# A change to a kernel

A Trainium2 kernel in Tile. Each change is traced through the code before it is run; then its result is given, and at the end why.

## The inputs

From the reference program:

~~~python
D_MODEL = 1024
BATCH = 1
SEQ = 512
DEPTH = 1
HEAD_DIM = 64
N_MOBA_HEADS = 6
N_SB_HEADS = 6
N_MEM_HEADS = 4
MOBA_WIDTH = N_MOBA_HEADS * HEAD_DIM
SB_WIDTH = N_SB_HEADS * HEAD_DIM
MEM_WIDTH = N_MEM_HEADS * HEAD_DIM
N_MEM = 256
MOBA_BLOCK = 256
MOBA_TOPK = 3
MOBA_QCHUNK = 64
SB_QBLOCK = 128
N_BUCKETS = 32
MAX_DISTANCE = 128
N_GROUPS = 4
EXPERTS_PER_GROUP = 8
N_EXPERTS = N_GROUPS * EXPERTS_PER_GROUP
EXPERT_TOPK = 2
D_EXPERT = 512
MOE_BLOCK = 256
N_BRANCH = 3
PROJ_WIDTH = 3 * MOBA_WIDTH + 3 * SB_WIDTH + MEM_WIDTH + N_BRANCH * D_MODEL
DEEPNORM_ALPHA = (2.0 * DEPTH) ** 0.25
DEEPNORM_BETA = (8.0 * DEPTH) ** -0.25
LN_EPS = 1e-5
NEG = -1e30
kernel_name = "hybrid_moba_stickbreak_memxattn_hiermoe_deepnorm"
_drawn_inputs = setup_inputs
def setup_inputs(seed: int = 0) -> dict:
    key = jax.random.key(seed)
    ks = jax.random.split(key, 20)
    f32 = jnp.float32
    L, D = DEPTH, D_MODEL
    def nrm(k, shape, scale):
        return jax.random.normal(k, shape, f32) * scale
    return {
        "x": nrm(ks[0], (BATCH, SEQ, D), 1.0),
        "mem": nrm(ks[1], (BATCH, N_MEM, D), 1.0),
        "w_in": nrm(ks[2], (L, D, PROJ_WIDTH), D ** -0.5),
        "w_mem_kv": nrm(ks[3], (L, D, 2 * MEM_WIDTH), D ** -0.5),
        "rel_bias": nrm(ks[4], (N_BUCKETS, N_MOBA_HEADS), 0.5),
        "w_br_moba": nrm(ks[5], (L, MOBA_WIDTH, D), MOBA_WIDTH ** -0.5),
        "w_br_sb": nrm(ks[6], (L, SB_WIDTH, D), SB_WIDTH ** -0.5),
        "w_br_mem": nrm(ks[7], (L, MEM_WIDTH, D), MEM_WIDTH ** -0.5),
        "w_out": nrm(ks[8], (L, D, D), D ** -0.5 * DEEPNORM_BETA),
        "ln1_g": 1.0 + nrm(ks[9], (L, D), 0.02),
        "ln1_b": nrm(ks[10], (L, D), 0.02),
        "w_router_group": nrm(ks[11], (L, D, N_GROUPS), D ** -0.5),
        "b_router_group": nrm(ks[12], (L, N_GROUPS), 0.01),
        "w_router_expert": nrm(ks[13], (L, D, N_EXPERTS), D ** -0.5),
        "b_router_expert": nrm(ks[14], (L, N_EXPERTS), 0.01),
        "w_gate": nrm(ks[15], (L, N_EXPERTS, D, D_EXPERT), D ** -0.5),
        "w_up": nrm(ks[16], (L, N_EXPERTS, D, D_EXPERT), D ** -0.5),
        "w_down": nrm(ks[17], (L, N_EXPERTS, D_EXPERT, D), D_EXPERT ** -0.5 * DEEPNORM_BETA),
        "ln2_g": 1.0 + nrm(ks[18], (L, D), 0.02),
        "ln2_b": nrm(ks[19], (L, D), 0.02),
    }
def setup_inputs(seed=0):
    import zlib
    import numpy as np
    out = dict(_drawn_inputs(seed))
    spreads = {}
    factors = {'b_router_group': 7.592, 'b_router_expert': 7.561, 'ln2_g': 2.913, 'ln2_b': 2.842}
    for name, (base, spread) in spreads.items():
        noise = np.random.default_rng([zlib.crc32(name.encode()), seed]).standard_normal(out[name].shape)
        drawn = base * np.exp(spread * noise) if base else spread * noise
        out[name] = __import__('jax').numpy.asarray(drawn.astype(out[name].dtype))
    for name, factor in factors.items():
        out[name] = (out[name] * factor).astype(out[name].dtype)
    return out
~~~

## The kernel

This version passes the check below. Parts that the changes do not touch are left out, as marked.

~~~python
import math
from contextlib import ExitStack
import numpy as np
import concourse.bass as bass
import concourse.tile as tile
from concourse import mybir
from concourse._compat import with_exitstack
from concourse.masks import make_identity
F32 = mybir.dt.float32
F32R = mybir.dt.float32r
BF16 = mybir.dt.bfloat16
I32 = mybir.dt.int32
# ... lines 13 to 16 left out
PSUM = bass.MemoryType.PSUM
DRAM = bass.MemoryType.DRAM
P = 128
S = 512
D = 1024
KT = D // P
TT = S // P
NE = 32
FE = 512
ALPHA = 2.0 ** 0.25
EPS = 1e-5
NEG = -1e30
N_EARLY = 7
WB, LOOK = 2, 1
F_M, F_A, F_B = 3.9, 3.9, 3.9
# ... lines 32 to 42 stand in the diff
OUT = ((0, 0), (0, 1), (1, 0), (1, 1), (2, 0), (3, 0), (2, 1), (3, 1))
ORDER = "G0 G1 T0 G2 L0 T1 G30 L1 R0 G31 A0 T2 L2 T3 R1 L3 R2 A1 R3 A2 A3"
@with_exitstack
def layer(ctx, tc, xT, xn, memT, w_qk, w_v, w_mk, w_mv, w_g, w_o, rb, oh, ln, wr, br,
          we, cst, out):
    nc = tc.nc
    ve, sc, pe, gp = nc.vector, nc.scalar, nc.tensor, nc.gpsimd
    def pool(name, bufs=1, space=None, side=None, waits=None):
        kw = dict(name=name, bufs=bufs)
        if waits is not None:
            kw["reuse_waits"] = waits
        if space is not None:
            kw["space"] = space
        if side is not None:
# ... lines 57 to 59 left out
    ident = cpool.tile([P, P], F32, name="ident")
    make_identity(nc, ident)
    sc.preload_act_table_set("natural_log_exp_and_others")
# ... lines 63 to 69 left out
    ps = pstk.enter_context(pool("ps1", space=PSUM))
# ... lines 71 to 75 left out
    xh = xp.tile([P, KT, S], F32R, name="xh")
    xl = xp.tile([P, KT, S], F32R, name="xl")
    yh = yp.tile([P, KT, S], F32R, name="yh")
    yl = yp.tile([P, KT, S], F32R, name="yl")
# ... lines 80 to 82 left out
    ve.tensor_copy(identb, ident)
    maskb = cpool.tile([P, P], BF16, name="maskb")
    def split(dst_h, dst_l, src, eng=None):
        if eng is ve:
            ve.tensor_copy(dst_h, src)
        else:
            sc.copy(dst_h, src)
        (gp if eng is gp else ve).tensor_tensor(out=dst_l, in0=src, in1=dst_h.bitcast(F32), op=ALU.subtract)
    def bank(tag):
        return ps.tile([P, 512], F32, name=tag, tag=tag, bufs={"pj": 3, "z": 4, "y": 1}[tag])
    def wload(src, cols=1024, keep=None, parts=1):
        raw = wp.tile([P, 1024], F32, name="wraw", tag="wraw", bufs=3)
        if keep is not None:
# ... lines 96 to 99 left out
        for i in range(parts):
            r = slice(i * cols // parts, (i + 1) * cols // parts)
            jobs.last = nc.sync.dma_start(raw[:, r], src[:, r])
            split(h[:, r], l[:, r], raw[:, r], None if keep is None else gp)
        return h, l
    def mm3(o, pairs, start=True, stop=True):
        n = len(pairs)
        for i, (lh, ll, rh, rl) in enumerate(pairs):
# ... lines 108 to 110 left out
    class Jobs:
        def __init__(self):
            self.jobs, self.pos, self.gen, self.loaded = [], 0, None, {}
        def add(self, name, src, body, cols=1024):
            self.jobs.append((name, src, cols, body))
# ... lines 116 to 118 left out
        def step(self):
            if self.pos >= len(self.jobs):
                return None
            if self.gen is None:
# ... lines 123 to 131 left out
        def fill(self, us):
            while us > 0:
                c = self.step()
                if c is None:
                    return
                us -= c
        def finish(self, name):
            last = max(i for i, j in enumerate(self.jobs) if j[0] == name)
            while self.pos <= last:
                self.step()
    jobs = Jobs()
    def proj_T(rhs_h, rhs_l, n, done):
        def body(w):
            o = bank("pj")
            for k in range(0, KT, 2):
                mm3(o[:, :n], [(w[0][:, j * P:(j + 1) * P], w[1][:, j * P:(j + 1) * P], rhs_h[:, j, :], rhs_l[:, j, :])
                               for j in (k, k + 1)], start=k == 0, stop=k == KT - 2)
# ... lines 149 to 151 left out
    def put_q(res):
        def done(o):
            for a in range(2):
                qh = ap.tile([P, S], F32R, name="qh", tag="qh", bufs=4)
                ql = ap.tile([P, S], F32R, name="ql", tag="ql", bufs=4)
                own, oth = H[a], H[1 - a]
                sc.mul(qh[own], o[own], 0.125)
                ve.scalar_tensor_tensor(out=ql[own], in0=o[own], scalar=0.125, in1=qh[own].bitcast(F32),
                                        op0=ALU.mult, op1=ALU.subtract)
                ve.tensor_copy(qh[oth], qh[own].bitcast(F32))
                ve.tensor_copy(ql[oth], ql[own].bitcast(F32))
                res.append((qh, ql))
        return done
    def put_k(res, n=S, dst=None):
        def done(o):
            for a in range(2):
                kk = ap.tile([P, S], F32R, name="kk", tag="kk", bufs=4) if dst is None else dst[a]
                sc.copy(kk[H[a], :n], o[H[a], :n])
                res.append(kk)
            for a in range(2):
                own, oth = H[a], H[1 - a]
                ve.tensor_tensor(out=res[a][oth, :n], in0=o[own, :n], in1=res[a][own, :n].bitcast(F32), op=ALU.subtract)
        return done
    def add_v(name, first, v):
        acc = {}
        def chunk(s, c):
            def body(w):
                for t in (2 * s, 2 * s + 1):
# ... lines 180 to 185 left out
                    if c == 3:
                        sc.copy(v[:, t, :], acc[t][:, :384])
# ... lines 188 to 192 left out
    def put_y(i, yps):
        sc.copy(yh[:, i, :], yps)
        ve.tensor_tensor(out=yl[:, i, :], in0=yps, in1=yh[:, i, :].bitcast(F32), op=ALU.subtract)
    last_exp = [None]
    class Soft:
        def __init__(self, q, k, v, vcol, ytile, i, bias):
            self.q, self.k, self.v, self.vcol, self.ytile, self.i, self.bias = q, k, v, vcol, ytile, i, bias
            self.w = 256 if bias is None else (i + 1) * P
        def scores(self):
# ... lines 202 to 204 left out
            for a in range(2):
# ... lines 206 to 210 left out
                src = o[:, :w]
                if self.bias is not None:
                    ve.tensor_tensor(out=s_[:, :w], in0=src, in1=self.bias[a][:, :w][:, ::-1], op=ALU.add)
                    src = s_[:, :w]
# ... lines 215 to 219 left out
        def turn(self):
            w = self.w
            self.pT = []
            for a in range(2):
                tp = bank("z")
                for j in range(w // P):
                    pe.transpose(tp[:, j * P:(j + 1) * P], self.p[a][:, j * P:(j + 1) * P], ident)
                pT = ap.tile([P, 512], F32, name="pT", tag="pT", bufs=6)
                sc.copy(pT[:, :w], tp[:, :w])
                self.pT.append(pT)
# ... lines 230 to 294 left out
    for c in range(2):
        raw = mp.tile([P, 1024], F32, name="mraw", tag="mraw", bufs=2)
        n = FIRST[c]
        for i in range(0, 4, 4 // n):
            ks, r = slice(4 * c + i, 4 * c + i + 4 // n), slice(i * 256, (i + 4 // n) * 256)
            nc.sync.dma_start(raw[:, r], memT[:, c * 1024 + i * 256:c * 1024 + (i + 4 // n) * 256])
            split(mh[:, ks, :], ml[:, ks, :], raw[:, r].rearrange("p (k t) -> p k t", t=256))
# ... lines 302 to 305 left out
    for k2 in range(4):
# ... lines 307 to 310 left out
        split(xh[:, 2 * k2:2 * k2 + 2, :], xl[:, 2 * k2:2 * k2 + 2, :], raw.rearrange("p (k t) -> p k t", t=S),
              None if k2 % 2 else gp)
    jobs.finish("mem")
# ... lines 314 to 325 left out
    def add_gate(n):
        def done(o):
            t = gpool.tile([P, S], F32, name="gt", tag="gt", bufs=N_EARLY)
            after(sc.activation(out=t, in_=o, func=AF.Sigmoid), last_exp[0])
# ... lines 330 to 344 left out
    def bias():
        ve.memset(rbt[32:33, :], 1.0)
        sc.dma_start(rbt[0:32, :], rb)
        sc.dma_start(oht, oh)
# ... lines 349 to 351 left out
        sc.dma_start(scr, vrow)
        sc.dma_start(bh[:, :, 0:256], bass.AP(scr.tensor, scr.offset, [[1, P], [384, 6], [1, 256]]))
        sc.dma_start(far, scr[:, 382:383].rearrange("h c -> c h").to_broadcast([P, 6]))
        gp.tensor_copy(bh[:, :, 256:512], far.unsqueeze(2).to_broadcast([P, 6, 256]))
# ... lines 356 to 364 left out
    jobs.finish("qm0")
    for pr in range(2):
        jobs.finish(f"qm{pr}")
# ... lines 368 to 371 left out
    for pr in range(3):
        jobs.finish(f"a{pr}")
        if pr == 0:
            jobs.finish("va")
        for i in range(TT):
            advance(Soft(qa[pr], ka[pr], va, 128 * pr, pr, i, (bh[:, 2 * pr, :], bh[:, 2 * pr + 1, :])), F_A)
    for pr in range(3):
        jobs.finish(f"b{pr}")
        if pr == 0:
            jobs.finish("vb")
# ... lines 382 to 388 left out
    x1 = x1pool.tile([P, TT, D], F32, name="x1")
    ring2 = ctx.enter_context(pool("ring2", bufs=RB, side="right", waits="tile"))
# ... lines 391 to 395 left out
    def add_branch(ct):
        def body(w):
            acc = gpool.tile([P, S], F32, name="macc", tag="macc", bufs=1)
            tmp = gpool.tile([P, S], F32, name="mtmp", tag="mtmp", bufs=1)
            for b, ks in enumerate((range(0, 3), range(3, 6), range(6, 8))):
                g = gts[3 * ct + b]
# ... lines 402 to 404 left out
                if b == 0:
                    ve.tensor_tensor(out=acc, in0=o, in1=g, op=ALU.mult)
                else:
                    ve.tensor_tensor(out=tmp, in0=o, in1=g, op=ALU.mult)
                    ve.tensor_tensor(out=acc, in0=acc, in1=tmp, op=ALU.add)
                yield 1.8
            p = mpool if ct < 6 else wo2[0]
            mg[ct] = (p.tile([P, S], F32R, name="mgh", tag="mgh", bufs=2),
                      p.tile([P, S], F32R, name="mgl", tag="mgl", bufs=2))
            split(mg[ct][0], mg[ct][1], acc)
        jobs.add(f"br{ct}", w_g[4 * ct + 3], body)
    def add_out(ct):
        def body(w):
            mh_, ml_ = mg[ct]
            for t in range(TT):
                ts = slice(t * P, (t + 1) * P)
                for c in range(2):
                    r = slice(c * 512, (c + 1) * 512)
                    o = bank("z")
                    mm3(o, [(mh_[:, ts], ml_[:, ts], w[0][:, r], w[1][:, r])])
                    if ct == 0:
                        ve.scalar_tensor_tensor(out=x1[:, t, r], in0=x1[:, t, r], scalar=ALPHA, in1=o,
                                                op0=ALU.mult, op1=ALU.add)
# ... lines 428 to 430 left out
        jobs.add(f"o{ct}", w_o[ct], body)
    g = N_EARLY
    for ct in range(6):
        while g < 3 * ct + 3:
            add_gate(g)
            g += 1
        add_branch(ct)
        if 0 < ct < 5:
            add_out(ct - 1)
# ... lines 440 to 446 left out
    def ring():
        k = nring[0] % (RA + RB + RC + RD)
        nring[0] += 1
        if k < RB:
            return ring2.tile([P, HALF], F32, name="r2", tag="r2")
        if k < RA + RB:
            return ring1.tile([P, HALF], F32, name="r1", tag="r1")
        if k < RA + RB + RC:
            return ring3.tile([P, HALF], F32, name="r3", tag="r3")
        return ring4.tile([P, HALF], F32, name="r4", tag="r4")
    def fetch(e, j, c, t=None):
        t = ring() if t is None else t
        if isinstance(e, int):
            cuts = (0, HALF // 2, HALF) if (e, j, c) == (NE - 1, 2, 1) else (0, HALF)
            for a, b in zip(cuts, cuts[1:]):
                after(nc.sync.dma_start(t[:, a:b], we[e, j, :, c * HALF + a:c * HALF + b]), lastw[0])
        else:
# ... lines 464 to 474 stand in the diff
    brt = op.tile([P, 40], F32, name="brt")
    for ct in range(6):
        jobs.finish(f"br{ct}")
        if ct == 3:
            lastw[0] = jobs.last
            for i in range(2):
                after(nc.sync.dma_start(lnb[:, i, :], ln[i:i + 1, :].to_broadcast([P, D])), lastw[0])
            after(nc.sync.dma_start(wrt, wr), lastw[0])
# ... lines 483 to 489 stand in the diff
    wo2[0] = ostk.enter_context(pool("wo2", side="right", waits="tile"))
    wo = [wload(w_o[k], keep=wo2[0]) for k in (4, 5, 6, 7)]
    jobs.finish("br7")
    lastw[0] = jobs.last
    pstk.close()
    ps = ctx.enter_context(pool("ps2", space=PSUM, waits="tile"))
    def bank3(tag):
        return ps.tile([P, 512], F32, name=tag, tag=tag, bufs={"gu": 2, "dn": 2, "xgp": 1, "ht": 1, "cb": 2}[tag])
    half = cpool.tile([P, 1], F32, name="half")
    ve.memset(half, -0.5)
    rw = op.tile([P, TT, 96], F32, name="rw")
    sm = op.tile([P, TT, 8], F32, name="sm")
    def norm(t, sm, gb, sp):
        v, x = sm[:, t, :], x1[:, t, :]
        ve.tensor_scalar(out=v[:, 2:3], in0=v[:, 0:1], scalar1=v[:, 1:2], scalar2=-1.0 / D, op0=ALU.add, op1=ALU.mult)
        sq = sp.tile([P, D], BF16, name="sq", tag="sq", bufs=1)
        sc.activation(out=sq, in_=x, func=AF.Square, bias=v[:, 2:3], accum_out=v[:, 3:4])
        ve.tensor_scalar(out=v[:, 4:5], in0=v[:, 3:4], scalar1=1.0 / D, scalar2=EPS, op0=ALU.mult, op1=ALU.add)
        gp.tensor_tensor(out=v[:, 5:6], in0=v[:, 4:5], in1=half, op=ALU.pow)
        for i in range(2):
            h = slice(i * 512, (i + 1) * 512)
            ve.scalar_tensor_tensor(out=x[:, h], in0=x[:, h], scalar=v[:, 2:3], in1=gb[:, 0, h],
                                    op0=ALU.add, op1=ALU.mult)
        for i in range(2):
            h = slice(i * 512, (i + 1) * 512)
            ve.scalar_tensor_tensor(out=x[:, h], in0=x[:, h], scalar=v[:, 5:6], in1=gb[:, 1, h],
                                    op0=ALU.mult, op1=ALU.add)
    wstk.close()
    ring1 = ctx.enter_context(pool("ring1", bufs=RA, waits="tile"))
    xbp = ctx.enter_context(pool("xb", waits="tile"))
    rpool = ctx.enter_context(pool("rout", waits="tile"))
    gpool2 = ctx.enter_context(pool("slots", waits="tile"))
    cs = rpool.tile([P, CW], F32, name="cs")
# ... lines 523 to 533 stand in the diff
    tok1, npair, lim, tile0 = cs[:, 128:132], cs[:, 132:148], cs[:, 148:180], cs[:, 180:184]
    trib = rpool.tile([P, P], BF16, name="trib")
    oneb = rpool.tile([P, P], BF16, name="oneb")
    ve.tensor_copy(trib, cs2[:, 0:128])
    ve.memset(oneb, 1.0)
    e64b = rpool.tile([P, NE], BF16, name="e64b")
    ve.tensor_copy(e64b, cs2[:, 128:160])
    gmx = rpool.tile([P, TT, 16, 3], F32, name="gmx")
    d0 = rpool.tile([P, TT, 2, 16], F32, name="d0")
    ab = rpool.tile([P, TT, NE], BF16, name="ab")
    wk = rpool.tile([P, TT, 2, 2], F32, name="wk")
    oh2 = rpool.tile([P, TT, 2, NE], F32, name="oh2")
    dst = rpool.tile([P, TT, 2], F32, name="dst")
    i32 = i128[:, 0:NE]
    def turn_x(t):
        xts = []
        for c in range(2):
            tp = bank3("gu")
            xt = op.tile([P, 4, P], F32, name="xt", tag="xt", bufs=XTB)
            for j in range(4):
                k = 4 * c + j
                pe.transpose(tp[:, j * P:(j + 1) * P], x1[:, t, k * P:(k + 1) * P], ident)
            sc.copy(xt.rearrange("p k t -> p (k t)"), tp)
            xts.append(xt)
        return xts
    def route(t, xts):
        lp = bank3("cb")[:, 0:40]
        for k in range(KT):
            pe.matmul(lp, xts[k // 4][:, k % 4, :], wrt[:, k * 40:(k + 1) * 40], start=k == 0, stop=k == KT - 1)
# ... lines 563 to 566 left out
        ve.tensor_tensor(out=lg, in0=lp, in1=brt, op=ALU.add)
        ve.max(mg, lg[:, 0:8])
        ve.max_index(ix[:, 0:8], mg, lg[:, 0:8])
        ve.tensor_scalar(out=pen, in0=i128[:, 0:4], scalar1=ix[:, 0:1], scalar2=NEG, op0=ALU.not_equal, op1=ALU.mult)
        ve.tensor_tensor(out=lm.rearrange("p (g e) -> p g e", e=8), in0=lg[:, 8:40].rearrange("p (g e) -> p g e", e=8),
                         in1=pen.unsqueeze(2).to_broadcast([P, 4, 8]), op=ALU.add)
        ve.max(m8, lm)
        ve.max_index(ix[:, 8:16], m8, lm)
        ve.tensor_scalar(out=a0, in0=i32, scalar1=ix[:, 8:9], scalar2=None, op0=ALU.is_equal)
        ve.scalar_tensor_tensor(out=ab[:, t, :], in0=i32, scalar=ix[:, 9:10], in1=a0, op0=ALU.is_equal, op1=ALU.add)
        ve.tensor_scalar(out=a1, in0=i32, scalar1=ix[:, 9:10], scalar2=None, op0=ALU.is_equal)
    def rank(t):
        w = rw[:, t, :]
        a0, a1 = oh2[:, t, 0, :], oh2[:, t, 1, :]
        cp = bank3("ht")[:, 0:NE]
# ... lines 582 to 586 left out
        ve.tensor_tensor(out=c2, in0=cp, in1=lim, op=ALU.is_gt)
        ve.scalar_tensor_tensor(out=c2, in0=c2, scalar=BIG, in1=cp, op0=ALU.mult, op1=ALU.add)
        junk = op.tile([P, NE], F32, name="junk", tag="junk", bufs=1)
        for j, a in enumerate((a0, a1)):
            ve.scalar_tensor_tensor(out=junk, in0=a, scalar=1.0, in1=c2, op0=ALU.mult, op1=ALU.mult,
                                    accum_out=dst[:, t, j:j + 1])
    last_act = [None]
    for t in range(TT):
        ve.tensor_copy(wk[:, t, :, 1], tok1[:, t:t + 1].to_broadcast([P, 2]))
        ve.tensor_copy(gmx[:, t, :, 2], tok1[:, t:t + 1].to_broadcast([P, 16]))
    def settle():
        lg, mg, m8 = rw[:, :, 0:4], rw[:, :, 72:80], rw[:, :, 80:88]
        q = op.tile([P, TT, 8], F32, name="rq")
        ve.tensor_tensor(out=q[:, :, 0:4], in0=lg, in1=mg[:, :, 0:1].to_broadcast([P, TT, 4]), op=ALU.subtract)
        ve.tensor_tensor(out=q[:, :, 4], in0=m8[:, :, 1], in1=m8[:, :, 0], op=ALU.subtract)
        last_act[0] = sc.activation(out=q[:, :, 0:5], in_=q[:, :, 0:5], func=AF.Exp)
        ve.tensor_reduce(out=q[:, :, 5], in_=q[:, :, 0:4], axis=AX.X, op=ALU.add)
        ve.scalar_tensor_tensor(out=q[:, :, 5], in0=q[:, :, 4], scalar=1.0, in1=q[:, :, 5], op0=ALU.add, op1=ALU.mult)
        ve.reciprocal(out=wk[:, :, 0, 0], in_=q[:, :, 5])
        ve.tensor_tensor(out=wk[:, :, 1, 0], in0=wk[:, :, 0, 0], in1=q[:, :, 4], op=ALU.mult)
        g2 = op.tile([P, 2 * TT, 2, NE], F32, name="g2", tag="sq", bufs=1)[:, 0:TT]
        ve.tensor_tensor(out=g2.rearrange("p t j e -> p (t j) e"), in0=oh2.rearrange("p t j e -> p (t j) e"),
                         in1=wk.rearrange("p t j c -> p (t j) c")[:, :, 0:1].to_broadcast([P, 2 * TT, NE]), op=ALU.mult)
        ve.tensor_tensor(out=gmx[:, :, :, 0:2], in0=g2[:, :, 0, :].rearrange("p t (a b) -> p t a b", b=2),
                         in1=g2[:, :, 1, :].rearrange("p t (a b) -> p t a b", b=2), op=ALU.add)
        ve.tensor_tensor(out=d0.rearrange("p t j a -> p (t j) a"),
                         in0=dst.rearrange("p t j -> p (t j)").unsqueeze(2).to_broadcast([P, 2 * TT, 16]),
                         in1=npair.unsqueeze(1).to_broadcast([P, 2 * TT, 16]), op=ALU.add)
    class Pair:
        def __init__(self, p):
            self.p, self.y_h, self.y_l = p, [None, None], [None, None]
        def start(self):
            if self.p < 2:
                self.sel = gpool2.tile([P, TT, P], F32, name="sel", tag="sel", bufs=2)
            else:
                self.sel = gpool2.tile([P, 2 * TT, P], BF16, name="sel", tag="sel", bufs=2)[:, 0:TT, :]
            self.xg = gpool2.tile([P, KT, P], F32, name="xg", tag="xg", bufs=2)
        def select(self, t, d=None):
            if d is None:
# ... lines 626 to 630 left out
        def gather(self, c, bank="xgp"):
            o = bank3(bank)
            for j in range(4):
                k = 4 * c + j
                if self.p < 2:
                    srcs = [(x1[:, t, k * P:(k + 1) * P], self.sel[:, t, :]) for t in range(TT)]
                else:
                    srcs = [(xb[0][:, i, t, k * P:(k + 1) * P], self.sel[:, t, :]) for t in range(TT) for i in range(3)]
                for i, (a, b) in enumerate(srcs):
                    pe.matmul(o[:, j * P:(j + 1) * P], a, b, start=i == 0, stop=i == len(srcs) - 1)
            sc.copy(self.xg[:, 4 * c:4 * c + 4, :], o.rearrange("p (k t) -> p k t", t=P))
        def info(self):
            sp = bank3("ht")
            for t in range(TT):
                if self.p < 2:
                    pe.matmul(sp[:, 0:3], self.sel[:, t, :], gmx[:, t, self.p, :], start=t == 0, stop=t == TT - 1)
                else:
                    for i in range(3):
                        pe.matmul(sp[:, 0:3], self.sel[:, t, :], gmb[0][:, i, t, self.p, :], start=t + i == 0,
# ... lines 650 to 657 stand in the diff
            spot = self.si[0:n, 4:8]
            ve.tensor_tensor(out=spot, in0=self.si[0:n, 2:3].to_broadcast([n, TT]), in1=tile0[0:n], op=ALU.subtract)
            ve.tensor_tensor(out=self.sT[0:n].rearrange("p (t i) -> p t i", i=P), op=ALU.is_equal,
                             in0=spot.unsqueeze(2).to_broadcast([n, TT, P]),
                             in1=i128[0:n].unsqueeze(1).to_broadcast([n, TT, P]))
        def room(self, c, dt=F32R):
# ... lines 664 to 675 stand in the diff
                    o = bank3(banks[c])
                    r = slice(c * 512, (c + 1) * 512)
                    sT = self.sT[0:n, t * P:(t + 1) * P]
                    if self.y_h[c] is None:
                        pe.matmul(o, sT.bitcast(F32), self.y_l[c][0:n], start=True, stop=True)
                    else:
                        pe.matmul(o, sT, self.y_h[c][0:n], start=True, stop=False)
                        pe.matmul(o, sT, self.y_l[c][0:n], start=False, stop=True)
                    if sums is None:
                        ve.tensor_tensor(out=x1[:, t, r], in0=x1[:, t, r], in1=o, op=ALU.add)
                    else:
                        ve.scalar_tensor_tensor(out=x1[:, t, r], in0=x1[:, t, r], scalar=1.0, in1=o, op0=ALU.mult,
                                                op1=ALU.add, accum_out=sums[:, t, c:c + 1])
    xb = [None]
    def split3(c):
        r = slice(c * 512, (c + 1) * 512)
        for t in range(TT):
            d = late[0].tile([P, 512], F32, name="r3", tag=("sT", "sq")[t % 2], bufs=1)
            b = [xb[0][:, i, t, r] for i in range(3)]
            sc.copy(b[0], x1[:, t, r])
            ve.tensor_tensor(out=d, in0=x1[:, t, r], in1=b[0], op=ALU.subtract)
            sc.copy(b[1], d)
            ve.tensor_tensor(out=b[2], in0=d, in1=b[1], op=ALU.subtract)
    def split_gates():
        gmb[0] = g = late[0].tile([P, 3, TT, 16, 3], BF16, name="gmb")
        f = lambda a: a.rearrange("p t a c -> p (t a c)")
        r = late[0].tile([P, TT * 48], F32, name="gr", tag="sq", bufs=1)
        ve.tensor_copy(f(g[:, 0]), f(gmx))
        ve.tensor_tensor(out=r, in0=f(gmx), in1=f(g[:, 0]), op=ALU.subtract)
        ve.tensor_copy(f(g[:, 1]), r)
        ve.tensor_tensor(out=f(g[:, 2]), in0=r, in1=f(g[:, 1]), op=ALU.subtract)
    late, gmb = [None], [None]
    pairs = [Pair(p) for p in range(16)]
    pairs[0].start()
    first = []
    def project(t, cols=(0, 1)):
        ts = slice(t * P, (t + 1) * P)
        os_ = [bank3("dn") for c in cols]
        for ks in (range(3), range(3, 4)):
            for c, o in zip(cols, os_):
                r = slice(c * 512, (c + 1) * 512)
                mm3(o, [(mg[4 + k][0][:, ts], mg[4 + k][1][:, ts], wo[k][0][:, r], wo[k][1][:, r]) for k in ks],
                    start=ks[0] == 0, stop=ks[0] == 3)
        for c, o in zip(cols, os_):
            r = slice(c * 512, (c + 1) * 512)
            ve.scalar_tensor_tensor(out=x1[:, t, r], in0=x1[:, t, r], scalar=1.0, in1=o, op0=ALU.mult, op1=ALU.add,
# ... lines 722 to 724 left out
    def gather0(t):
        for k in range(KT):
            pe.matmul(first[k // 4][:, k % 4 * P:k % 4 * P + P], x1[:, t, k * P:(k + 1) * P], pairs[0].sel[:, t, :],
                      start=t == 0 and k % 4 == 0, stop=t == TT - 1, skip_group_check=True)
    def place(t):
        rank(t)
        pairs[0].select(t, (dst[:, t, 0:1], dst[:, t, 1:2]))
    with tc.manual_schedule(engines={mybir.EngineType.PE}):
        xt_ = {}
        for step in ORDER.split():
            t = int(step[1])
            if step[0] == "G":
                project(t, (0, 1) if len(step) == 2 else (int(step[2]),))
                if t == 0:
                    first += [bank3("xgp"), bank3("cb")]
            elif step[0] == "T":
                xt_[t] = turn_x(t)
            elif step[0] == "L":
                route(t, xt_[t])
            elif step[0] == "R":
# ... lines 745 to 748 left out
    for c in range(2):
        sc.copy(pairs[0].xg[:, 4 * c:4 * c + 4, :], first[c].rearrange("p (k t) -> p k t", t=P))
    over = []
    def overflow_table():
        ov = late[0].tile([P, 8, NE], F32, name="ov", tag="ov", bufs=1)
        ove = late[0].tile([1, 20], F32, name="ove")
        ovi = late[0].tile([1, 20], I32, name="ovi")
        dv = late[0].tile([P, TT, 2], F32, name="dv")
        over.extend((ovi, dv))
        ovt = late[0].tile([1, 16, NE], F32, name="ovt", tag="sT", bufs=1)
        cp = bank3("ht")[:, 0:NE]
        for t in range(TT):
            pe.matmul(cp, oneb, ab[:, t, :], start=t == 0, stop=t == TT - 1)
        cnt, nb, inc, exc = (ov[:, i, :] for i in range(4))
        ve.tensor_copy(cnt, cp)
        ve.tensor_scalar(out=nb, in0=cnt, scalar1=64.5, scalar2=None, op0=ALU.is_gt)
        for j in range(2, 8):
            ve.scalar_tensor_tensor(out=nb, in0=cnt, scalar=64.0 * j + 0.5, in1=nb, op0=ALU.is_gt, op1=ALU.add)
        ve.memset(ov[:, 4, :], 1.0)
        ve.tensor_tensor_scan(out=inc, data0=ov[:, 4, :], data1=nb, initial=0.0, op0=ALU.mult, op1=ALU.add)
        ve.tensor_tensor(out=exc, in0=inc, in1=nb, op=ALU.subtract)
        ve.tensor_tensor(out=ovt, in0=ov[0:1, 2:3, :].to_broadcast([1, 16, NE]),
                         in1=i128[0:1, 0:16].unsqueeze(2).to_broadcast([1, 16, NE]), op=ALU.is_le)
        ve.tensor_reduce(out=ove[:, 0:16], in_=ovt, axis=AX.X, op=ALU.add)
        ve.tensor_scalar(out=ove[:, 0:16], in0=ove[:, 0:16], scalar1=float(NE - 1), scalar2=None, op0=ALU.min)
        ve.tensor_copy(ove[:, 16:17], ov[0:1, 2, NE - 1:NE])
        ve.tensor_copy(ovi[:, 0:17], ove[:, 0:17])
        hi, low, base, rf = ov[:, 5, 0:8], ov[:, 5, 8:16], ov[:, 5, 16:24], ov[:, 5, 24:32]
        for t in range(TT):
            for j in range(2):
                ve.scalar_tensor_tensor(out=ov[:, 6, :], in0=oh2[:, t, j, :], scalar=1.0, in1=lim,
                                        op0=ALU.mult, op1=ALU.mult, accum_out=ov[:, 5, 16 + 2 * t + j:17 + 2 * t + j])
        ve.tensor_tensor(out=rf, in0=dst.rearrange("p a b -> p (a b)"), in1=base, op=ALU.subtract)
        ve.tensor_scalar(out=hi, in0=rf, scalar1=0.5 * BIG, scalar2=-BIG, op0=ALU.is_gt, op1=ALU.mult)
        ve.scalar_tensor_tensor(out=rf, in0=rf, scalar=63.5, in1=hi, op0=ALU.add, op1=ALU.add)
        ve.tensor_scalar(out=hi, in0=rf, scalar1=63.5, scalar2=None, op0=ALU.is_gt)
        for j in range(2, 8):
            ve.scalar_tensor_tensor(out=hi, in0=rf, scalar=64.0 * j - 0.5, in1=hi, op0=ALU.is_gt, op1=ALU.add)
        for t in range(TT):
            for j in range(2):
                ve.scalar_tensor_tensor(out=ov[:, 6, :], in0=oh2[:, t, j, :], scalar=1.0, in1=exc,
                                        op0=ALU.mult, op1=ALU.mult, accum_out=ov[:, 5, 16 + 2 * t + j:17 + 2 * t + j])
        ve.tensor_scalar(out=low, in0=base, scalar1=64.0, scalar2=-64.0, op0=ALU.mult, op1=ALU.add)
        ve.tensor_tensor(out=low, in0=low, in1=rf, op=ALU.add)
        ve.tensor_scalar(out=hi, in0=hi, scalar1=0.5, scalar2=-8192.0, op0=ALU.is_lt, op1=ALU.mult)
        ve.tensor_tensor(out=dv.rearrange("p a b -> p (a b)"), in0=low, in1=hi, op=ALU.add)
    ostk.close()
    ring3 = ctx.enter_context(pool("ring3", bufs=RC, waits="tile"))
    ep = ctx.enter_context(pool("ep", side="right", waits="tile"))
    ring4 = ctx.enter_context(pool("ring4", bufs=RD, side="right", waits="tile"))
# ... lines 799 to 812 stand in the diff
        ve.tensor_tensor(out=dst[a], in0=src[a], in1=lo[a], op=ALU.add)
        return dst
    def colmm(o, n, lhs, rhs):
        for k in range(n):
# ... lines 817 to 929 stand in the diff
            pairs[15].combine((t,), (c,), sm2, (("cb", "cb", "xgp", "ht")[t], ("gu", "gu", "cb", "cb")[t]))
            sq = late[0].tile([P, 512], BF16, name="sq2", tag="sq", bufs=1)
            sc.activation(out=sq, in_=x1[:, t, r], func=AF.Square, bias=v[:, 0:1], scale=-0.5 * D,
                          accum_out=v[:, 3 + c:4 + c])
    def last_norm(gb):
        def inner(t, halves=(0, 1)):
            for i in halves:
                h = slice(i * 512, (i + 1) * 512)
                ve.scalar_tensor_tensor(out=x1[:, t, h], in0=x1[:, t, h], scalar=sm2[:, t, 5:6], in1=gb[:, 0, h],
                                        op0=ALU.add, op1=ALU.mult)
        def outer(t, halves=(0, 1)):
            for i in halves:
                h = slice(i * 512, (i + 1) * 512)
                x, rs = x1[:, t, h], sm2[:, t, 7:8]
                if (t, i) in SHARED:
                    sc.mul(x, x, rs)
                    gp.tensor_tensor(out=x, in0=x, in1=gb[:, 1, h], op=ALU.add)
                else:
                    ve.scalar_tensor_tensor(out=x, in0=x, scalar=rs, in1=gb[:, 1, h], op0=ALU.mult, op1=ALU.add)
        def variance():
            v = [sm2[:, :, i] for i in range(8)]
            ve.scalar_tensor_tensor(out=v[3], in0=v[3], scalar=EPS * D ** 3 / 4.0, in1=v[4], op0=ALU.add, op1=ALU.add)
            ve.scalar_tensor_tensor(out=v[3], in0=v[3], scalar=4.0 / D ** 3, in1=v[6], op0=ALU.mult, op1=ALU.subtract)
            gp.tensor_tensor(out=v[7], in0=v[3], in1=half.to_broadcast([P, TT]), op=ALU.pow)
        m, d = sm2[:, :, 5], sm2[:, :, 6]
        ve.tensor_tensor(out=m, in0=sm2[:, :, 0], in1=sm2[:, :, 1], op=ALU.add)
        ve.tensor_scalar(out=m, in0=m, scalar1=-1.0 / D, scalar2=None, op0=ALU.mult)
        ve.scalar_tensor_tensor(out=d, in0=sm2[:, :, 0], scalar=2.0 / D, in1=m, op0=ALU.mult, op1=ALU.add)
        ve.tensor_tensor(out=d, in0=d, in1=d, op=ALU.mult)
# ... lines 959 to 964 left out
        outer(0, (1,))
        outer(1)
        inner(2)
        outer(2)
        inner(3)
        outer(3)
        for t, i in OUT:
            h = slice(i * 512, (i + 1) * 512)
            nc.sync.dma_start(out[t * P:(t + 1) * P, h], x1[:, t, h])
    def choose(p):
# ... lines 975 to 990 stand in the diff
        e = nc.sync.value_load(ovi[0:1, bass.ds(i, 1)], min_val=0, max_val=NE - 1)
        pair = Pair(0)
        sel = gpool2.tile([P, 2, TT, 64], F32, name="sel_o", tag="sel", bufs=2)
        selb = gpool2.tile([P, 4 * TT, 64], BF16, name="selb_o", tag="sel", bufs=2)[:, 0:TT, :]
        for t in range(TT):
            for j in range(2):
                ve.tensor_scalar(out=sel[:, j, t, :], in0=i128[:, 0:64], scalar1=dv[:, t, j:j + 1], scalar2=None,
                                 op0=ALU.is_equal)
        ve.tensor_tensor(out=selb, in0=sel[:, 0], in1=sel[:, 1], op=ALU.add)
        ve.tensor_scalar(out=dv, in0=dv, scalar1=-64.0, scalar2=None, op0=ALU.add)
        sp = bank3("ht")
        for t in range(TT):
            for j in range(2):
                pe.matmul(sp[0:64, 0:2], sel[:, j, t, :], wk[:, t, j, :], start=t + j == 0, stop=t + j == TT)
        pair.si = ep.tile([P, 8], F32, name="si", tag="si", bufs=3)
        ve.tensor_copy(pair.si[0:64, 0:1], sp[0:64, 0:1])
        ve.tensor_copy(pair.si[0:64, 2:3], sp[0:64, 1:2])
        pair.xg = gpool2.tile([P, KT, P], F32, name="xg", tag="xg", bufs=2)
        o = bank3("xgp")
        for k in range(KT):
            for t in range(TT):
                for j in range(3):
# ... lines 1013 to 1031 stand in the diff
        last_sums(1)
        last_norm(lnb2[0])
_ORDER = ["xT", "xn", "memT", "w_qk", "w_v", "w_mk", "w_mv", "w_g", "w_o", "rb", "oh", "ln", "wr", "br", "we", "cst"]
def layout(inputs):
    f=np.float32
    g=lambda n: np.asarray(inputs[n])
    x=g("x")[0]; mem=g("mem")[0]; w=g("w_in")[0]; wk=g("w_mem_kv")[0]
    def kp(a):
        return a.reshape(8,128,-1).transpose(1,0,2)
    c=np.ascontiguousarray
    qk=[]
# ... lines 1043 to 1046 left out
    d["xT"]=c(kp(x.T.copy()).reshape(128,4096))
    d["xn"]=c(x)
    d["memT"]=c(kp(mem.T.copy()).reshape(128,2048))
# ... lines 1050 to 1058 left out
    gs=[]
    for ct in range(8):
        for b in range(3): gs.append(kp(w[:,2560+1024*b+128*ct:2560+1024*b+128*ct+128]).reshape(128,1024))
        gs.append(kp(wbr[:,128*ct:128*ct+128]).reshape(128,1024))
    d["w_g"]=c(np.stack(gs))
# ... lines 1064 to 1072 left out
    d["ln"]=c(np.stack([g("ln1_g")[0],g("ln1_b")[0],g("ln2_g")[0],g("ln2_b")[0]]))
# ... lines 1074 to 1094 left out
def kernel(**inputs):
# ... lines 1096 to 1102 left out
    for name in _ORDER:
        a = laid[name]
        arrays[f"in_{name}_dram"] = a
        args.append(nc.dram_tensor(f"in_{name}_dram", a.shape, _mybir.dt.from_np(a.dtype), kind="ExternalInput").ap())
    args.append(nc.dram_tensor("out_0_dram", (S, D), F32, kind="ExternalOutput").ap())
# ... lines 1108 to 1110 left out
    return r.results[0]["out_0_dram"].reshape(1, S, D)
~~~

## The check

Each version is built for the chip and then run in the instruction-level simulator with its race detector on. The run must end, and the outputs must be finite and agree with the reference within bounds. A version can fail by a data race, a semaphore race, a deadlock, NaN or inf, wrong values, a read of memory that it has not written, or a refusal by the build. The simulator fills memory that was never written with NaN and refuses most reads of bytes that still belong to an earlier tile. Tile gives a tile its slot at its first write; tiles of one tag take their slots in the order in which the code first writes them, while other ready work may be reordered; a deadlock over slots is found when the kernel is built. The race detector takes semaphore waits and drains, with what follows from them, as order. Queue order serves between TensorE's matmuls and transposes, except in the row-tile case below; on another engine it does not order a compute instruction's write after an earlier compute instruction's read, whatever the distance. It also counts as data races, when nothing orders them, two engines on one PSUM bank and 32-partition quadrant, reads included; two matmuls from different row tiles of one tiling mode into one bank and quadrant; and two Pool instructions in which different Q7 cores both read or both write the same 16 partitions, the cores being counted from each operand's start partition. A wait on an engine's compute instruction covers its earlier compute instructions. Most reads of SBUF or PSUM bytes last written under another tensor's name are refused, padding included.

## Change 1, to the kernel above

~~~diff
--- before.py
+++ after.py
@@ -32,11 +32,10 @@
 H = (slice(0, 64), slice(64, 128))
 RA, RB, RC, RD = 6, 4, 4, 2
 HALF = 2048
-AHEAD = (10, 11, 2, 20, 21)
+MIDP = 8
 CW = 184
 BIG = 8192.0
 SHARED = ((1, 0), (1, 1), (2, 0), (2, 1))
-MID = 17
 XTB = 2
 HTB = 1
 FIRST = (2, 1)
@@ -464,11 +463,20 @@
             nc.sync.dma_start(t, we[bass.ds(e, 1), j].rearrange("o p f -> p (o f)")[:, c * HALF:(c + 1) * HALF])
         return t
     pieces = {}
-    def prefetch(e, j, cs=(0, 1), ts=(None, None)):
-        for c, t in zip(cs, ts):
-            pieces[e, j, c] = fetch(e, j, c, t)
     def weights(e, j, c):
-        return pieces.pop((e, j, c)) if isinstance(e, int) and (e, j, c) in pieces else fetch(e, j, c)
+        if (e, j, c) not in pieces:
+            ahead(1)
+        return pieces.pop((e, j, c))
+    def pieces_of(p):
+        return [(e, j, c) for j in range(3) for c in range(2) for e in (2 * p, 2 * p + 1)]
+    todo = [x for p in range(16) for x in pieces_of(p)]
+    todo[4:15] = todo[4:6] + todo[8:15] + todo[6:8]
+    taken = [0]
+    def ahead(n, ts=()):
+        for i in range(n):
+            e, j, c = todo[taken[0]]
+            taken[0] += 1
+            pieces[e, j, c] = fetch(e, j, c, ts[i] if i < len(ts) else None)
     lnb = op.tile([P, 2, D], F32, name="lnb")
     wrt = op.tile([P, KT * 40], F32, name="wrt")
     cs2 = op.tile([P, 160], F32, name="cs2")
@@ -483,7 +491,7 @@
             after(nc.sync.dma_start(brt, br.to_broadcast([P, 40])), lastw[0])
         if ct in (2, 4):
             lastw[0] = jobs.last
-            prefetch(ct // 2 - 1, 0)
+            ahead(2)
     jobs.finish("g23")
     jobs.load(len(jobs.jobs) - 1)
     xstk.close()
@@ -523,11 +531,8 @@
     nc.sync.dma_start(cs, cst[:, 0:CW])
     nc.sync.dma_start(cs2, cst[:, CW:CW + 160])
     t = xbp.tile([P, 3 * HALF], F32, name="xb", tag="xb")
-    prefetch(1, 1, ts=(t[:, 0:HALF], t[:, HALF:2 * HALF]))
-    prefetch(0, 2, ts=(t[:, 2 * HALF:], None))
-    prefetch(1, 2)
-    prefetch(2, 0)
-    prefetch(2, 1, (0,))
+    ahead(3, [t[:, i * HALF:(i + 1) * HALF] for i in range(3)])
+    ahead(RA)
     i128 = cs[:, 0:128]
     i128b = rpool.tile([P, P], BF16, name="i128b")
     ve.tensor_copy(i128b, i128)
@@ -650,8 +655,7 @@
                                   stop=t + i == TT + 1)
             si = ep.tile([P, 8], F32, name="si", tag="si", bufs=3)
             ve.tensor_copy(si[:, 0:3], sp[:, 0:3])
-            ve.tensor_copy(si[0:64, 3:4], sp[64:128, 1:2])
-            self.gate = (si[0:64, 0:1], si[0:64, 3:4])
+            ve.tensor_copy(si[H[1], 0:1], sp[H[1], 1:2])
             self.si = si
         def places(self, n=P):
             self.sT = late[0].tile([P, S], F32R, name="sT", tag="sT", bufs=1)
@@ -664,12 +668,11 @@
             if dt is F32R:
                 self.y_h[c] = late[0].tile([P, 512], F32R, name=f"y_h{c}", tag=f"y_h{c}", bufs=1)
             self.y_l[c] = late[0].tile([P, 512], dt, name=f"y_l{c}", tag=f"y_l{c}", bufs=1)
-        def finish(self, c, q, o, inplace=False):
+        def finish(self, c, o):
             if self.y_h[c] is None:
-                fold(self.y_l[c], o, q)
+                sc.copy(self.y_l[c], o)
             else:
-                y = fold(None if inplace else ep.tile([P, 512], F32, name="yo", tag="g", bufs=1), o, q)
-                split(self.y_h[c][H[q]], self.y_l[c][H[q]], y[H[q]])
+                split(self.y_h[c], self.y_l[c], o)
         def combine(self, ts, cs=(0, 1), sums=None, banks=("cb", "cb"), n=P):
             for t in ts:
                 for c in cs:
@@ -799,14 +802,11 @@
     once = ExitStack()
     oncep = once.enter_context(pool("once", side="right", waits="tile"))
     t = oncep.tile([P, 2 * HALF], F32, name="once")
-    prefetch(0, 1, ts=(t[:, 0:HALF], t[:, HALF:]))
-    prefetch(2, 1, (1,))
-    prefetch(3, 0)
-    prefetch(3, 1)
-    prefetch(2, 2, (0,))
+    ahead(2, [t[:, 0:HALF], t[:, HALF:]])
+    ahead(RC + RD)
     after(sc.preload_act_table(AF.Silu), last_act[0])
-    def fold(dst, src, q=0):
-        a, b = H[q], H[1 - q]
+    def fold(dst, src):
+        a, b = H
         lo = ep.tile([P, 512], F32, name="lo", tag="lo", bufs=1)
         sc.copy(lo[a], src[b])
         dst = lo if dst is None else dst
@@ -817,113 +817,76 @@
             pe.matmul(o[H[k % 2]], lhs(k), rhs(k), start=k < 2, stop=k >= n - 2)
     def row(tag, dt=F32):
         return ep.tile([64, 512], dt, name=tag, tag=tag, bufs=1)
-    def up(e, q, pair, j, t):
-        w = [weights(e, j, c) for c in range(2)]
+    def up(p, j):
         o = bank3("gu")
-        colmm(o, KT, lambda k: pair.xg[:, k, H[q]], lambda k: w[k // 4][:, k % 4 * 512:k % 4 * 512 + 512])
-        fold(t, o)
-        return t
-    def hidden(g, u, gate):
-        sc.activation(out=g, in_=g, func=AF.Silu)
-        ve.scalar_tensor_tensor(out=u, in0=u, scalar=gate, in1=g, op0=ALU.mult, op1=ALU.mult)
-    def turn(u):
+        for k in range(KT):
+            for q in range(2):
+                if k % 4 == 0:
+                    w = held[q] = weights(2 * p + q, j, k // 4)
+                pe.matmul(o[H[q]], pairs[p].xg[:, k, H[q]], held[q][:, k % 4 * 512:k % 4 * 512 + 512],
+                          start=k == 0, stop=k == KT - 1)
+        return o
+    def hidden(p, g, u):
+        gs = ep.tile([P, 512], F32, name="g", tag="g", bufs=1)
+        hs = ep.tile([P, 512], F32, name="u", tag="u", bufs=1)
+        sc.activation(out=gs, in_=g, func=AF.Silu)
+        ve.scalar_tensor_tensor(out=hs, in0=u, scalar=pairs[p].si[:, 0:1], in1=gs, op0=ALU.mult, op1=ALU.mult)
+        return hs
+    def turn(u, n=P):
         hp = bank3("ht")
         for k in range(4):
-            pe.transpose(hp[:, k * 64:(k + 1) * 64], u[:, k * P:(k + 1) * P], ident[0:64, 0:64])
-        hT = late[0].tile([P, 4, 64], F32, name="hT", tag="hT", bufs=2)
-        sc.copy(hT.rearrange("p a b -> p (a b)"), hp[:, 0:256])
+            pe.transpose(hp[:, k * n:(k + 1) * n], u[:, k * P:(k + 1) * P], ident[0:n, 0:n])
+        hT = late[0].tile([P, 4, P], F32, name="hT", tag="hT", bufs=1)
+        sc.copy(hT[:, :, 0:n], hp[:, 0:4 * n].rearrange("p (k t) -> p k t", t=n))
         return hT
-    def product(e, hT, c):
-        w = weights(e, 2, c)
+    def down(p, hT, c):
+        pair = pairs[p]
+        pair.room(c, F32 if p == 15 and c == 1 else F32R)
         o = bank3("dn")
-        colmm(o, 4, lambda k: hT[:, k, :], lambda k: w[:, k * 512:(k + 1) * 512])
-        return o
-    def down(e, hT, c):
-        pair, q = pairs[e // 2], e % 2
-        if q == 0:
-            pair.room(c, F32 if e == NE - 2 and c == 1 else F32R)
-        pair.finish(c, q, product(e, hT, c))
+        w = [weights(2 * p + q, 2, c) for q in range(2)]
+        for k in range(4):
+            for q in range(2):
+                pe.matmul(o[H[q]], hT[:, k, H[q]], w[q][:, k * 512:(k + 1) * 512], start=k == 0, stop=k == 3)
+        pair.finish(c, o)
     sm2 = rpool.tile([P, TT, 8], F32, name="sm2")
-    def spread(t, c):
-        r = slice(c * 512, (c + 1) * 512)
-        o = bank3("xgp")
-        pe.matmul(o, ones[0], t[0][0:1, r], start=True, stop=True)
-        sc.copy(t[1][:, r], o)
-    held, lnb2, ones = [None], [], [None]
-    def expert(e):
-        p, q = divmod(e, 2)
-        prev = held[0]
-        g = up(e, q, pairs[p], 0, row("g"))
-        if prev is not None:
-            hT = turn(prev)
-        if e == NE - 2:
-            lnt = (ring(), ring())
-            nc.sync.dma_start(lnt[0][0:1, :], ln[2:4, :].rearrange("(o a) b -> o (a b)", o=1))
-            lnb2.append(lnt[1].rearrange("p (a b) -> p a b", b=D))
-            ones[0] = late[0].tile([1, P], F32, name="ones", tag="ov", bufs=1)
-            ve.memset(ones[0], 1.0)
-            spread(lnt, 0)
-        if q == 0 and 0 < p < 15:
-            pairs[p + 1].gather(0)
-        elif q == 1 and p > 0:
+    held, lnb2 = [None, None], []
+    def pair_step(p):
+        g = up(p, 0)
+        if p > 0:
             pairs[p - 1].combine((0,))
             pairs[p - 1].combine((1,), banks=("xgp", "ht"))
-        u = up(e, q, pairs[p], 1, row("u"))
-        hidden(g, u, pairs[p].gate[q])
-        held[0] = u
-        if e == NE - 2:
-            spread(lnt, 1)
-        for c in range(2):
-            if q == 1 and p > 0 and c == 0:
-                pairs[p - 1].combine((2,))
-                pairs[p - 1].combine((3,), banks=("xgp", "ht"))
-            if prev is not None:
-                if e == 1 and c == 1:
-                    hT1 = turn(u)
-                down(e - 1, hT, c)
-                if e == NE - 2:
-                    spread(lnt, 2 + c)
-        if q == 0 and p > 0:
-            pairs[p - 1].places()
-        if e == 1:
-            for c in range(2):
-                down(1, hT1, c)
-            held[0] = None
-            pairs[1].gather(0)
-            pairs[1].gather(1, "cb")
-            pairs[1].info()
-        elif q == 0 and 0 < p < 15:
-            pairs[p + 1].gather(1)
-            pairs[p + 1].info()
-        if e == 0:
+        u = up(p, 1)
+        hs = hidden(p, g, u)
+        if p == 0:
             once.close()
             late[0] = ctx.enter_context(pool("late", side="right", waits="tile"))
             split_gates()
-        if e == 1:
+        else:
+            pairs[p - 1].combine((2,))
+            pairs[p - 1].combine((3,), banks=("xgp", "ht"))
+        if p < 15:
+            pairs[p + 1].gather(0)
+        hT = turn(hs)
+        if p < 15:
+            pairs[p + 1].gather(1, "cb" if p == 0 else "xgp")
+            pairs[p + 1].info()
+        for c in range(2):
+            down(p, hT, c)
+        if p == 0:
             xb[0] = xbp.tile([P, 3, TT, D], BF16, name="xb", tag="xb")
             split3(0)
             split3(1)
             for t in range(TT):
                 sc.mul(x1[:, t, :], x1[:, t, :], ALPHA)
-        if e == 3:
+        if p == 1:
             overflow_table()
-    def last_expert():
-        e = NE - 1
-        g = up(e, 1, pairs[15], 0, row("g"))
-        hT = turn(held[0])
-        pairs[14].combine((0,))
-        pairs[14].combine((1,), banks=("xgp", "ht"))
-        u = up(e, 1, pairs[15], 1, row("u"))
-        hidden(g, u, pairs[15].gate[1])
-        pairs[14].combine((2,))
-        pairs[14].combine((3,), banks=("xgp", "cb"))
-        down(e - 1, hT, 0)
-        hT1 = turn(u)
-        down(e - 1, hT, 1)
-        hT = hT1
-        pairs[15].places()
-        down(e, hT, 0)
-        down(e, hT, 1)
+        if p != MIDP:
+            pairs[p].places()
+        if p == 15:
+            lnt = ring().rearrange("p (a b) -> p a b", b=D)
+            lnb2.append(lnt)
+            for i in range(2):
+                nc.sync.dma_start(lnt[:, i, :], ln[2 + i:3 + i, :].to_broadcast([P, D]))
     def last_sums(c):
         for t in range(TT):
             v, r = sm2[:, t, :], slice(c * 512, (c + 1) * 512)
@@ -975,16 +938,15 @@
         pairs[p].start()
         for t in range(TT):
             pairs[p].select(t)
-    def experts(es):
-        for e in es:
-            if e % 2 == 0 and e // 2 + 1 < 16:
-                choose(e // 2 + 1)
-            expert(e)
+    def steps(ps):
+        for p in ps:
+            if p + 1 < 16:
+                choose(p + 1)
+            pair_step(p)
     with tc.manual_schedule(engines={mybir.EngineType.PE}):
         pairs[0].info()
-        experts(range(MID + 1))
-    for h in AHEAD:
-        prefetch(MID + h // 10, h % 10)
+        steps(range(MIDP + 1))
+    ahead(RA + RB + RC + RD - 2)
     ovi, dv = over
     nov = nc.values_load(ovi[0:1, 16:17], min_val=0, max_val=16)
     with tc.For_i(0, nov, 1) as i:
@@ -1013,19 +975,30 @@
                     pe.matmul(o[:, k * 64:(k + 1) * 64], xb[0][:, j, t, k * P:(k + 1) * P], selb[:, t, :],
                               start=t + j == 0, stop=t + j == TT + 1)
         sc.copy(pair.xg[:, :, 0:64], o.rearrange("p (k t) -> p k t", t=64))
-        g = up(e, 0, pair, 0, row("g"))
-        u = up(e, 0, pair, 1, late[0].tile([64, 512], F32, name="uo", tag="sq", bufs=1))
-        hidden(g, u, pair.si[0:64, 0:1])
-        hT = turn(u)
+        room = [ring(), ring()]
+        def up1(j, t):
+            w = [fetch(e, j, c, room[c]) for c in range(2)]
+            o = bank3("gu")
+            colmm(o, KT, lambda k: pair.xg[:, k, 0:64], lambda k: w[k // 4][:, k % 4 * 512:k % 4 * 512 + 512])
+            return fold(t, o)
+        g = up1(0, row("g"))
+        u = up1(1, late[0].tile([64, 512], F32, name="uo", tag="sq", bufs=1))
+        sc.activation(out=g, in_=g, func=AF.Silu)
+        ve.scalar_tensor_tensor(out=u, in0=u, scalar=pair.si[0:64, 0:1], in1=g, op0=ALU.mult, op1=ALU.mult)
+        hT = turn(u, 64)
         pair.places(64)
         for c in range(2):
+            w = fetch(e, 2, c, room[c])
+            o = bank3("dn")
+            colmm(o, 4, lambda k: hT[:, k, 0:64], lambda k: w[:, k * 512:(k + 1) * 512])
+            y = fold(None, o)
             pair.y_h[c] = ep.tile([P, 512], F32R, name="y_ho", tag="g", bufs=1)
             pair.y_l[c] = late[0].tile([P, 512], F32R, name="y_lo", tag="sq", bufs=1)
-            pair.finish(c, 0, product(e, hT, c), True)
+            split(pair.y_h[c][0:64], pair.y_l[c][0:64], y[0:64])
             pair.combine(range(TT), (c,), n=64)
     with tc.manual_schedule(engines={mybir.EngineType.PE}):
-        experts(range(MID + 1, NE - 1))
-        last_expert()
+        pairs[MIDP].places()
+        steps(range(MIDP + 1, 16))
     with tc.manual_schedule(engines={mybir.EngineType.PE, mybir.EngineType.DVE, mybir.EngineType.Activation, mybir.EngineType.Pool,
                                      mybir.EngineType.SP}):
         last_sums(0)
~~~

### Trace

1. The hunks in order.
   - Constants: `AHEAD` and `MID` go, `MIDP = 8` comes.
   - `weights`/`pieces_of`/`todo`/`ahead` replace `prefetch`: ring tiles and the `pieces` dictionary.
   - The calls at `ct in (2, 4)`, after `xb` and after `once` become `ahead(...)`.
   - `info`: the gate of the second expert goes to `si[H[1], 0:1]`.
   - `finish`: no fold; `split` or `sc.copy` straight from the `dn` bank.
   - `fold` loses `q`. `up`, `hidden`, `turn` and `down` work on a pair: banks `gu`, `ht`, `dn`; tags `g`, `u`, `hT` (now one buffer, `[P, 4, P]`).
   - `expert`, `last_expert` and `spread` become `pair_step`. `lnt` becomes one ring tile filled by two broadcast DMAs.
   - Before the loop `ahead(14)`; in the loop two `room` tiles and `up1`; after it `pairs[MIDP].places()` and steps 9 to 15.

2. Order of `todo`. Each pair has 3·2·2 = 12 pieces, 192 in all. The slice assignment has 2+7+2 = 11 items for 11 places. Entries 0–3 are j=0 of experts 0 and 1; 4 (0,1,0), 5 (1,1,0), 6 (0,2,0), 7 (1,2,0), 8 (0,2,1), 9 (1,2,1), 10 (2,0,0), 11 (3,0,0), 12 (2,0,1), 13 (0,1,1), 14 (1,1,1), 15 (3,0,1), 16 (2,1,0) and onward unchanged.

3. Placement. `ahead(2)` twice: ring counts 0–3, `ring2` (4 slots). `ahead(3, ...)`: entries 4–6 in the three slices of `xb`. `ahead(RA)`: 7–12, counts 4–9, `ring1` (6 slots). `once` holds 13 and 14. `ahead(RC + RD)`: 15–20, counts 10–13 in `ring3` and 14–15 in `ring4`. The sum is 4+3+6+2+6 = 21, and the removed calls give 4+9+8 = 21.

4. Can `pieces.pop` miss its key after a single `ahead(1)`? Step 0 asks for the 12 pieces of experts 0 and 1; all lie in entries 0–9, 13 and 14. Step 1 asks for (2,0,0), (3,0,0), (2,0,1), (3,0,1), (2,1,0), (3,1,0), (2,1,1), (3,1,1), (2,2,0), all fetched, then (3,2,0), which is `todo[21]`. From there `up` asks k=0: q0, q1, then k=4: q0, q1, and `down` asks c then q, which is the order of `pieces_of`. No miss.

5. Ring slots. `todo[21]` has count 16, slot 0 of `ring2`, whose piece (0,0,0) was read in step 0. Every on-demand fetch is written after all earlier pieces have been read in code order, so a DMA waits only on earlier PE work, and PE is held in that order. No slot cycle.

6. Early storage. (0,1,1) and (1,1,1) in `once` are read by `up(0, 1)`, traced before `once.close()`. The `late` pool opens before `turn(hs)` needs `hT` and before `split_gates`. (0,2,0) in the old `xb` tile is read in `down(0, hT, 0)`; the new `xb` is made afterwards. Both `xb` tiles are 24576 bytes: 3·2048·4 and 3·4·1024·2.

7. `x1` in step 0. `gather(0)` and `gather(1)` for pair 1 read unscaled `x1` before `sc.mul(..., ALPHA)`, and `split3` stands before it too. The combine of pair 0 is in step 1, after scaling. `gather` of pair 2 reads `xb` and its `info` reads `gmb`, both written in step 0. The order of values is right.

8. `up`. `o[H[q]]` takes 128×64 stationary and 128×512 moving, fp32, with two accumulations in one bank. Does the start of q=1 clear the bits of q=0? The Trainium skill's PSUM page puts the zero region at the bank times the quadrants written; q=0 writes quadrants 0–1 and q=1 quadrants 2–3. Each gets one start at k=0. All contractions use 128 rows, so no two row tiles meet in a bank. Closed.

9. `hidden`. ACT reads `g` from PSUM and writes `gs`. The VectorE op reads `u` from PSUM, `gs` from SBUF and the pointer scalar `si[:, 0:1]`. The skill allows one PSUM tensor input; there is one. `gu` has two banks: `g` is held through the combines while `u` fills the other, and both are drained before step p+1 writes the next.

10. The gate. `si[:, 0:3]` takes `sp`, then `si[H[1], 0:1]` takes `sp[H[1], 1:2]`. Rows 0–63 keep expert 2p's gate and rows 64–127 get expert 2p+1's. Both are tracked writes to one tile on one engine before the read in `hidden`. Column 3 is no longer written; no printed line reads it, since `places` uses columns 2 and 4:8.

11. `turn` and `down`. Four 128-column fp32 transposes fill 512 columns, exactly one bank. `hT` is 2048 bytes in one buffer against 2·1024 before. Its refill in step p waits on `down(p-1)`, earlier on PE. `o[H[q]]` uses `hT[:, k, H[q]]` and `w[q]`, so rows match slots. `split` reads one PSUM operand. The whole 128 rows of `y_h` and `y_l` are written before `combine` reads them. For p=15, c=1, `y_h[1]` stays None, `y_l[1]` is F32 and the matmul takes `sT.bitcast(F32)`: both fp32.

12. One-buffer tags over a middle step, p=5. `pairs[4].combine` for all four t precedes `down(5)`, which takes `y_h0`, and precedes `pairs[5].places()`, which takes `sT`. In step 1 `overflow_table` takes `sT` for `ovt` after pair 0's combines and before `places(1)`. Banks `xgp` and `ht` go combine(3), `gather(0)`/`turn`, `gather(1)`/`info`, each drained by ACT or VectorE without needing later PE work.

13. Around the loop. After step 8, 108 pieces are taken, 5 outside the ring, so the count is 103, 7 mod 16. `ahead(14)` uses positions 7–15 and 0–4. `room` takes 5 and 6, in `ring1`, where 7, 8, 9 and 4 are live: six of six. Does the loop overwrite a prefetched piece? No, the two room slots are the remaining ones.

14. Other tiles across the loop. `places(8)` is deferred, so `sT` is free for `places(64)`. The `si` tiles of pairs 8 and 9 are live and the loop's is the third of three. `xg` of pair 9 is live and the loop's is the second of two. The selection tile of pair 9 is finished with after its `info`, so `sel` and `selb` fit. Pair 8's outputs sit in `y_h0` to `y_l1`, which the loop does not touch.

15. Loop body. `room[c]` is written by j=0, read by matmuls, then rewritten by j=1 and j=2: tracked write-after-read on one tile. `fold` writes rows 0–63 of `lo` and `split` reads only `y[0:64]`. `g` then `y_ho` share tag `g`, and `uo` then `y_lo` share `sq`; each earlier one has had its last read. `hT[:, k, 0:64]` reads what `turn(u, 64)` writes.

16. After the loop, step 9 eats entries 108–119; step 10 takes 120 and 121, then fetches `todo[122]` at position 7, whose piece 108 is consumed. At the end the count is 187+2 = 189, position 13, `ring3`: an old piece. `lnt` is `[P, 2, D]`, 2048 wide, with both rows written by DMA before `last_norm` reads.

17. Space: `g` and `u` have 2048 bytes per partition as before, `hT` is unchanged and `ones` is gone. No growth. No printed call still uses the removed names `prefetch`, `spread`, `product` or `gate`.

18. Weighing. No fault was met. The riskiest new accesses are the loop's `room` tiles beside 14 live pieces, closed by `ahead(RA + RB + RC + RD - 2)`, and the interleaved starts in one bank, closed by the quadrant zero region. Residual risk lies in omitted lines that might name `MID` or an old helper. The forecast is a pass.

Verdict before the run: it passes the check (chance of passing: 87 in 100).

### Result

The version passed the check. It also gave the right result on a Trainium2 chip.

## Why change 1 passed

A near version deadlocked:

~~~text
DeadlockException: Deadlock detected!
Tile sel_4923 (needed by I-4925, InstTensorScalarPtr from kernel.py::633) is waiting for a slot of tag 'sel' (without tag= or offset=, a tile's tag is its name) of pool 'slots' (bufs=2); all of that tag's slots are held by sel_4373, sel_4667.
Tile r3_4329 (needed by I-4331, InstTensorTensor from kernel.py::699) is waiting for a slot of tag 'sT' of pool 'late' (bufs=1); all of that tag's slots are held by sT_4299.
Tile cb_4437 (needed by I-4438, InstMatmult from kernel.py::685) is waiting for a slot of tag 'cb' (without tag= or offset=, a tile's tag is its name) of pool 'ps2' (bufs=2); all of that tag's slots are held by cb_4400, cb_4404.
[cut]
~~~

From that version to this one:

~~~diff
--- before.py
+++ after.py
@@ -871,5 +871,4 @@
             pairs[p + 1].gather(1, "cb" if p == 0 else "xgp")
             pairs[p + 1].info()
-        pairs[p].places()
         for c in range(2):
             down(p, hT, c)
@@ -882,4 +881,6 @@
         if p == 1:
             overflow_table()
+        if p != MIDP:
+            pairs[p].places()
         if p == 15:
             lnt = ring().rearrange("p (a b) -> p a b", b=D)
@@ -997,4 +998,5 @@
             pair.combine(range(TT), (c,), n=64)
     with tc.manual_schedule(engines={mybir.EngineType.PE}):
+        pairs[MIDP].places()
         steps(range(MIDP + 1, 16))
     with tc.manual_schedule(engines={mybir.EngineType.PE, mybir.EngineType.DVE, mybir.EngineType.Activation, mybir.EngineType.Pool,
~~~

The weakest place is step 0. `late` has one `sT` slot, used by `places`, by `split3` (tag `("sT", "sq")[t % 2]`) and by `ovt`. The deciding rule, from the message and the stated check, is that tiles of one tag take slots in code order of first write.

The near version called `pairs[p].places()` before `down`, so in step 0 pair 0's `sT` came before `split3`. It is released only after pair 0's `combine` in step 1. That `combine` adds into `x1`, so it must follow `sc.mul(x1[:, t, :], x1[:, t, :], ALPHA)`, which must follow `split3`'s reads of `x1`, which need the slot. The message shows both ends: `r3_4329` waits for tag `sT` held by `sT_4299`, and a `combine` matmul waits for a third `cb` tile, since undrained adds hold both banks. The `sel_4923` wait is likely downstream.

Here `if p != MIDP: pairs[p].places()` stands after `split3` and after `overflow_table`, so `r3` takes and frees the slot first. The `MIDP` exception keeps `sT` free for the loop's `places(64)`. That this second position alone would deadlock is likely, not run.

The trace in hindsight. The forecast was right, but the step meant to decide it, 12, covers the `sT` tag at p=5 and at `overflow_table` only. Step 7 orders `split3`'s values without noticing that its `r3` tile shares `sT`, so the riskiest slot was never closed. Step 14 did close the loop's use of `sT`.

Step 5 is false: "written after all earlier pieces have been read in code order". `down` fetches both experts' pieces before its first matmul, so (3,2,0) is fetched with (2,2,0) unread. What holds is that the tile 16 ring counts back has been read. The pass settles the doubt about names on left-out lines. Step 18 names the `room` tiles and interleaved starts, which hold.

To carry over. When a tile's first write moves within a step that shares a one-buffer tag, list every user of that tag, helpers such as `split3` included, and check that none waits for the slot while the holder's last reader depends on it.
